# A change to a kernel

A Trainium2 kernel in raw Bass. Each change is traced through the code before it is run; then its result is given, and at the end why.

## The inputs

From the reference program:

~~~python
D_MODEL = 1024
BATCH = 1
SEQ = 512
DEPTH = 1
N_MIXERS = 2
N_HYENA_LAYERS = (DEPTH + N_MIXERS - 1) // N_MIXERS
N_NA_LAYERS = DEPTH // N_MIXERS
GRID_W = 64
RMS_EPS = 1e-6
HY_SHORT_CONV = 3
HY_EMB_DIM = 33
HY_N_BANDS = (HY_EMB_DIM - 1) // 2
HY_FILTER_WIDTH = 64
HY_FAST_DECAY_PCT = 0.3
HY_SLOW_DECAY_PCT = 1.5
HY_DECAY_TARGET = 1e-2
NA_HEADS = 16
NA_HEAD_DIM = D_MODEL // NA_HEADS
NA_KH = 8
NA_KW = 16
FFN_HIDDEN = -(-8 * D_MODEL // (3 * 256)) * 256
DEPTH_2 = 2
CHUNK = 64
N_MEM = 256
A_GROUPS = 4
A_GROUP_DIM = 128
A_WIDTH = A_GROUPS * A_GROUP_DIM
A_BLOCK = 128
FOX_HEADS = 8
FOX_HEAD_DIM = 64
FOX_WIDTH = FOX_HEADS * FOX_HEAD_DIM
Q_BLOCK = 128
POOL_WINDOWS = (2, 4, 8, 16)
POOL_GROUP_DIM = 128
POOL_WIDTH = len(POOL_WINDOWS) * POOL_GROUP_DIM
CONV_WIDTH = 512
CONV_K = 3
MIX_WIDTH = 1024
EVEN_IN = 2 * A_WIDTH + 3 * FOX_WIDTH + FOX_HEADS
ODD_IN = POOL_WIDTH + 3 * CONV_WIDTH
XA_HEADS = 4
XA_HEAD_DIM = 128
XA_WIDTH = XA_HEADS * XA_HEAD_DIM
def setup_inputs(seed=0):
    out = dict(first_inputs(seed))
    for name, value in second_inputs(seed + 1).items():
        if name != "x":
            out[name + "_2"] = value
    return out
def setup_inputs(seed=0):
    import zlib
    import numpy as np
    out = dict(_drawn_inputs(seed))
    spreads = {}
    factors = {'norm_ffn': 2.74,
     'hy_f_b1': 8.0,
     'hy_f_b2': 8.0,
     'hy_f_b3': 8.0,
     'hy_f_freq': 8.0,
     'g_xa_2': 8.0,
     'g_mem_2': 5.503,
     'xa_gq_2': 8.0,
     'xa_gk_2': 8.0,
     'e_g_qn_2': 6.017,
     'e_g_kn_2': 5.236,
     'o_s_pool_2': 2.932}
    for name, (base, spread) in spreads.items():
        noise = np.random.default_rng([zlib.crc32(name.encode()), seed]).standard_normal(out[name].shape)
        drawn = base * np.exp(spread * noise) if base else spread * noise
        out[name] = __import__('jax').numpy.asarray(drawn.astype(out[name].dtype))
    for name, factor in factors.items():
        out[name] = (out[name] * factor).astype(out[name].dtype)
    return out
~~~

## The kernel

This version passes the check below. Parts that the changes do not touch are left out, as marked.

~~~python
import math
from contextlib import ExitStack, contextmanager
import numpy as np
import concourse.bass as bass
from concourse import mybir
P = 128
T = 512
D = 1024
KT = D // P
TT = T // P
FF = -(-(8 * D) // (3 * 256)) * 256
FT = FF // P
M = 256
BLK = 2048
HALF_BLK = BLK // 2
BLK_HALVES = (slice(0, HALF_BLK), slice(HALF_BLK, BLK))
# ... lines 17 to 101 left out
    def __init__(self, sem, step=1):
        self.sem, self.step, self.n, self.i, self.per = sem, step, 0, None, 0
# ... lines 104 to 106 left out
    def next(self, k=1):
        self.n += k
        return self.value()
# ... lines 110 to 119 left out
def build(nc, ins, out):
# ... lines 121 to 143 left out
    w_raw = [at(f"w_raw{s}", [P, BLK]) for s in range(2)]
    w_hi = [at(f"w_hi{s}", [P, BLK], F32R) for s in range(2)]
    w_lo = [at(f"w_lo{s}", [P, BLK], F32R) for s in range(2)]
    a_at = base[0]
    a_hi = at("a_hi", [P, KT, T], F32R)
    a_lo = at("a_lo", [P, KT, T], F32R)
    tmp_at = base[0]
    tmp = [at(f"tmp{i}", [P, T]) for i in range(5)]
    rstd = at("rstd", [P, T])
    sumsq_at = base[0]
    sumsq = at("sumsq", [P, T])
# ... lines 155 to 199 left out
    tap_abs = tmp[3:5]
# ... lines 201 to 216 left out
    for half, start in enumerate((eo_at, a_at)):
# ... lines 218 to 298 left out
    yo_hi = put("yo_hi", [P, KT, T], F32R)
    yo_lo = put("yo_lo", [P, KT, T], F32R)
    o_tok = at("o_tok", [P, TT, D], offset=a_at)
    acc = ctx.enter_context(nc.psum_tensor("acc", [P, 4, 512], F32))
    aux = ctx.enter_context(nc.psum_tensor("aux", [P, 4, 512], F32))
# ... lines 304 to 310 stand in the diff
    acc_ready = sem("acc_ready")
    acc_free = sem("acc_free")
    aux_ready = sem("aux_ready")
    aux_free = sem("aux_free")
    act_input = sem("act_input")
    act_result = sem("act_result")
# ... lines 317 to 376 left out
    def _(pe):
        lo_seen, acc_freed, aux_freed = Count(w_lo_ready), Count(acc_free), Count(aux_free)
# ... lines 379 to 390 left out
        def open_aux(name=None):
            if n_aux[0] >= 4:
                pe.wait_ge(aux_free, aux_freed.next())
            mark[name] = n_aux[0]
            n_aux[0] += 1
            return aux[:, (n_aux[0] - 1) % 4, :]
        def aux_result(name):
            pe.wait_ge(aux_free, mark[name] + 1)
        def operand(k=1):
            pe.wait_ge(pe_input, inputs.next(k))
        def second_half():
            pe.wait_ge(w_lo_ready, lo_seen.next())
        def block_in(k, width, whole=False):
            if block_outs:
                pe.wait_ge(w_lo_ready, lo_seen.next(2 if whole else 1))
            else:
                lo_seen.next()
                pe.wait_ge(first_lo, 1)
            s = len(block_outs) % 2
            return [w[s][:, 0:k * width].rearrange("p (k c) -> p k c", k=k) for w in (w_hi, w_lo)]
# ... lines 411 to 416 left out
        def wide_block(r_hi, r_lo, kt=KT, outs=2, between=None, wait_from=KT, n=T, rows=P, name=None,
                       inside=None, each=None, low_from=KT):
            wh, wl = block_in(kt, rows * outs, whole=kt * rows * outs <= HALF_BLK)
            for o in range(outs):
                bank = open_acc((name, o))
                for k in range(kt):
                    if each and o == 0:
                        each(k)
                    if k >= wait_from and o == 0:
                        operand()
                    if k >= low_from and o == 0:
                        pe.wait_ge(c_lo_ready, k - low_from + 1)
                    if inside and o == 1 and k == kt // 2:
                        inside()
                    if o == 0 and k * rows * outs == HALF_BLK:
                        second_half()
                    cs = slice(o * rows, (o + 1) * rows)
                    last = exact(bank[0:rows, 0:n], wh[:, k, cs], wl[:, k, cs], r_hi[:, k, 0:n], r_lo[:, k, 0:n],
                                 k == 0, k == kt - 1)
                last.then_inc(acc_ready, 1)
                if between and o == 0:
                    between()
            block_done(outs)
        def token_blocks(l_hi, l_lo, tiles, name=None, between=None, inside=None):
            banks = []
            for b in range(2):
# ... lines 443 to 459 left out
                if between and b == 0:
                    between()
        def stats(sums=sumsq, wait=True):
# ... lines 463 to 482 left out
        def out_projection(r_hi, r_lo, ready=0, after_first=None, low_from=KT):
            for j in range(4):
                wide_block(r_hi, r_lo, wait_from=ready if j == 0 else KT, low_from=low_from if j == 0 else KT)
# ... lines 486 to 494 left out
                pe.wait_ge(sine_ready, j)
            plain(("layer", j), (fw1, fw2, fw3)[j][:, :], hbuf[0:64, :] if j else feat[:, :], rows=P if j == 2 else 64)
        pe.wait_ge(in_ident, 16)
        pe.wait_ge(in_gain, 16)
        transposes("gain", [row_a[0:8, :]])
# ... lines 500 to 505 stand in the diff
            pe.wait_ge(in_param, 16 * (len(PARAM_A) - 1 + len(PARAM_B) + len(PARAM_64)))
# ... lines 507 to 514 stand in the diff
                pe.wait_ge(in_half[half], 64)
            last_taps = (half, n) == (1, TT - 1)
            banks = [open_aux(("taps", half, n, r)) for r in range(2)]
            if last_taps:
                open_aux("spare")
            for r in range(2):
                rows = slice(64 * r, 64 * (r + 1))
# ... lines 522 to 528 stand in the diff
            operand()
            bank = open_aux("x roots")
            for t in range(TT):
                last = nc.tensor.matmul(bank[:, t * P:(t + 1) * P], small[:, 32 + t:33 + t].to_broadcast([P, P]), ident,
                                        start=True, stop=True)
# ... lines 534 to 543 stand in the diff
        def signal(half, in_acc):
            for t in range(TT):
                par, j = t // 2, t % 2
                transposes(("s", half, t), [s_t[:, 4 * half + ct, 256 * j:256 * (j + 1)]
                                            .rearrange("c (n two) -> c two n", two=2)[:, par, :] for ct in range(4)],
                           in_acc=in_acc)
        def tap_norms():
# ... lines 551 to 555 left out
            for h, sums in enumerate((sumsq, sq)):
# ... lines 557 to 560 left out
        def forward(what, half, f, in_acc, middle=None):
# ... lines 562 to 598 left out
        aux_result(("s", 0, TT - 1))
# ... lines 600 to 623 left out
        def swiglu(last=False):
            wide_block(a_hi, a_lo, inside=stats, wait_from=0)
            wide_block(a_hi, a_lo)
            with counted_loop(pe, FT // 2 - 1, {lo_seen: 4, acc_freed: 4}):
                for _ in range(2):
                    wide_block(a_hi, a_lo)
# ... lines 630 to 661 left out
        def even_sums():
            pe.wait_ge(acc_free, n_acc[0] - 2)
            stats_columns(sumsq, tmp[4])
# ... lines 665 to 684 left out
        wide_block(a_hi, a_lo, inside=even_sums, wait_from=0)
        wide_block(a_hi, a_lo, between=even_roots)
        pe.wait_ge(in_even, 16 * 4)
        transposes("w_sp", [w_sp[:, g, :] for g in range(4)])
        token_blocks(a_hi, a_lo, TT, name="g")
        wh, wl = block_in(KT, 8, whole=True)
        bank = open_acc("f")
        open_acc("f spare")
        for k in range(KT):
            last = exact(bank[0:8, :], wh[:, k, :], wl[:, k, :], a_hi[:, k, :], a_lo[:, k, :], k == 0, k == KT - 1)
        last.then_inc(acc_ready, 2)
        block_done(2)
        token_blocks(a_hi, a_lo, TT, name="q", inside=gmlps)
        def head_transposes(name, raw):
            pe.wait_ge(raw_scaled, 1 if name == "q" else 2)
            for i in range(PAIRS):
                transposes((name, i), [raw[:, t, i * P:(i + 1) * P] for t in range(TT)])
        token_blocks(a_hi, a_lo, TT, name="k", between=lambda: head_transposes("q", q_raw))
        token_blocks(a_hi, a_lo, TT, name="v", between=lambda: head_transposes("k", k_raw))
        operand()
        aux_result(("k", PAIRS - 1))
        assert n_acc[0] % 2 == 0
        def mixed_values(p):
            aux_result(("T", p, TT - 1, 1))
# ... lines 709 to 752 left out
        for o in range(2):
            cs = slice(o * P, (o + 1) * P)
            for k in range(KT - 1):
                if o == 0 and k >= 4:
                    aux_result(("O", k - 4))
# ... lines 758 to 770 left out
        def cross(layer):
# ... lines 772 to 775 left out
            def query_columns(first):
# ... lines 777 to 782 left out
                if first == 0:
                    for t in range(TT):
                        last = nc.tensor.matmul(bank[:, 8 + t:9 + t], sumsq[:, t * P:(t + 1) * P], ones[:, 0:1],
# ... lines 786 to 802 left out
            def mix(h):
                aux_result(("turned", layer, h, 1))
                if h == 0:
                    aux_result(("value", layer, 1))
# ... lines 807 to 812 left out
            aux_result(("mem", layer, 3))
            token_blocks(m_hi, m_lo, 2, name=("key", layer))
            wide_block(a_hi, a_lo, wait_from=0, name=("query", layer, 0))
            key_transposes()
            wide_block(a_hi, a_lo, name=("query", layer, 1), inside=lambda: query_columns(0))
            aux_result(("key", layer, 1))
# ... lines 819 to 850 left out
            def crossed(k, outs):
                aux_result(("mixed", layer, k))
# ... lines 853 to 867 left out
            wide_block(xo_hi, xo_lo, kt=4, outs=4)
        cross(0)
        swiglu()
        wide_block(a_hi, a_lo, inside=stats, wait_from=0)
        wide_block(a_hi, a_lo)
# ... lines 873 to 877 left out
        for j in range(2):
            wide_block(a_hi, a_lo)
            wide_block(a_hi, a_lo)
            if j == 0:
                pool_products(range(4))
            wide_block(a_hi, a_lo)
        out_projection(yo_hi, yo_lo, ready=4, after_first=lambda: memory_transposes(1))
        cross(1)
        swiglu(last=True)
    @block.vector
    def _(dve):
        V = nc.vector
        acc_done, acc_read = Count(acc_ready), Count(acc_free)
        aux_done, aux_read = Count(aux_ready), Count(aux_free)
# ... lines 892 to 908 left out
        def for_pe(ins):
            signal_with(ins, to_pe)
# ... lines 911 to 921 left out
        def take_aux():
# ... lines 923 to 925 left out
            return aux[:, (n_aux[0] - 1) % 4, :]
        def free_aux(ins, again=False):
            signal_with(ins, aux_read)
            if again:
                settle()
        def inverse_root(dst, src, n, scratch, psum, eps):
            half, t = scratch
            first = V.tensor_scalar(half, src, 0.5 / n, 0.5 * eps, ALU.mult, ALU.add)
            if psum:
                free_aux(first, again=True)
# ... lines 936 to 938 left out
        def newton(dst, half, t):
            step(V.tensor_scalar(dst.bitcast(I32), half.bitcast(I32), -0.5, float(0x5F3759DF - (1 << 22) - (1 << 31)),
                                 ALU.mult, ALU.add))
            for n_step in range(3):
                step(V.tensor_tensor(t, dst, dst, ALU.mult))
                step(V.tensor_tensor(t, t, half, ALU.mult))
                yield V.scalar_tensor_tensor(dst, t, 1.5, dst, ALU.subtract, ALU.mult)
# ... lines 946 to 948 left out
        NEWTON = (tmp[2][:, :], tmp[3][:, :])
        def stats():
            root(rstd[:, :], take_aux(), D, NEWTON)
        def halve(hi, lo, src, last=for_pe):
            last(V.tensor_tensor(lo, src, hi.bitcast(F32), ALU.subtract))
        def operand_low(k, gain):
            acted()
            for_pe(V.scalar_tensor_tensor(a_lo[:, k, :], x[:, k, :], gain, a_hi[:, k, :].bitcast(F32),
                                          ALU.mult, ALU.subtract))
        def squares_of(k, bank):
            acted()
            if k == 0:
                ins = V.tensor_copy(sumsq[:, :], bank)
            else:
                ins = V.tensor_tensor(sumsq[:, :], sumsq[:, :], bank, ALU.add)
            free_acc(ins, again=True)
        def add_square(k, sums, square, last=None):
            last = last or (for_pe if k == KT - 1 else step)
            if k == 0:
                last(V.tensor_copy(sums[:, :], square[:, :]))
            else:
                last(V.tensor_tensor(sums[:, :], sums[:, :], square[:, :], ALU.add))
# ... lines 971 to 973 left out
        def normed_sum(add, next_gain, after_second=None):
# ... lines 975 to 983 left out
                if k == 1 and after_second:
                    squares_of(*late.pop())
                    after_second()
            squares_of(*late.pop())
        step(V.memset(ones[:, :], 1.0))
# ... lines 989 to 1002 stand in the diff
            rows = P if j == 2 else 64
            h, turns = take_aux()[0:rows, :], kbuf[0:rows, :]
            step(V.tensor_scalar(h, h, par("hy_f_b%d" % (j + 1), rows=rows), par("hy_f_freq", rows=rows), ALU.add, ALU.mult))
            magic = 1.5 * 2.0 ** 23
            step(V.tensor_scalar(turns, h, 1.0 / (2 * math.pi), magic, ALU.mult, ALU.add))
# ... lines 1008 to 1011 left out
            free_aux(ins)
# ... lines 1013 to 1036 left out
        def taps(half, n):
# ... lines 1038 to 1050 left out
            signal_with(V.tensor_tensor(eo[:, 1, n, :], tap0[:, :], banks[1], ALU.subtract), pairs_formed)
        free_aux(V.tensor_copy(rstd[:, :], take_aux()), again=True)
# ... lines 1053 to 1062 left out
        def take_four(in_acc):
# ... lines 1064 to 1068 left out
            return acc if in_acc else aux
# ... lines 1070 to 1079 left out
        def signal(half, in_acc):
            banks = take_four(in_acc)
            for b in (slice(0, 2), slice(2, 4)):
                acted()
                free_two(V.tensor_tensor(s_lo[half][:, b, :], banks[:, b, :], s_hi[half][:, b, :].bitcast(F32), ALU.subtract),
                         in_acc)
        def filter_sums(f, in_acc):
            banks = take_four(in_acc)
            acted()
            V.tensor_tensor(g_pm[:, f, 1, :, :], banks[:, 0:2, :], odd_part[:, :, :], ALU.subtract)
# ... lines 1090 to 1092 left out
        def signal_sums(in_acc, last=for_act):
            banks = take_four(in_acc)
            acted()
            step(V.tensor_tensor(banks[:, 2:4, :], banks[:, 0:2, :], odd_part[:, :, :], ALU.subtract))
# ... lines 1097 to 1103 left out
        def products(half, f, in_acc):
            banks = acc if in_acc else aux
            raw = y_raw[half]
            if (half, f) != (0, 0):
                dve.wait_ge(g_summed, 2 * half + f)
            for sign in (1, 0):
# ... lines 1110 to 1114 left out
                V.tensor_tensor(re, prod[:, 0, :], banks[:, b + 1, :], ALU.subtract)
# ... lines 1116 to 1123 left out
            V.tensor_tensor(raw[:, f, :], prod[:, 0, :], banks[:, 3, :], ALU.add)
            for_act(V.tensor_tensor(raw[:, 2 + f, :], prod[:, 1, :], banks[:, 2, :], ALU.add))
            V.tensor_tensor(raw[:, 4 + f, :], prod[:, 0, :], banks[:, 3, :], ALU.subtract)
            free_two(V.tensor_tensor(raw[:, 6 + f, :], prod[:, 1, :], banks[:, 2, :], ALU.subtract), in_acc)
        def by_parity(ap):
            return ap.rearrange("p (n two) -> p two n", two=2)
        def gated(half, ct, in_acc):
# ... lines 1131 to 1133 left out
            (free_acc if in_acc else free_aux)(V.tensor_tensor(by_parity(s_t[:, k, :]), bank, by_parity(x0[:, k, :]), ALU.mult))
# ... lines 1135 to 1142 left out
        dve.wait_ge(aux_free, mark["norms"] + 1)
        filter_sums(0, True)
        step(V.reciprocal(small[:, 32:40], small[:, 32:40]))
        for n in (2, 3):
            dve.wait_ge(eo_hi_ready, TT + n + 1)
            for hi, lo, j in ((e_hi, e_lo, 0), (o_hi, o_lo, 1)):
                V.tensor_tensor(lo[1][:, n, :], eo[:, j, n, :], hi[1][:, n, :].bitcast(F32), ALU.subtract)\
# ... lines 1150 to 1160 left out
        signal_sums(True, last=step)
# ... lines 1162 to 1164 left out
        V.tensor_tensor(y_lo[1][:, ts, :], y_raw[1][:, ts, :], y_hi[1][:, ts, :].bitcast(F32), ALU.subtract)\
# ... lines 1166 to 1178 left out
        def hidden_pair(first):
            for j in range(2):
                free_acc(V.tensor_tensor(tmp[j][:, :], take_acc(), rstd[:, :], ALU.mult))
            for j in range(2):
                acted()
                free_acc(V.tensor_tensor(tmp[2 + j][:, :], take_acc(), rstd[:, :], ALU.mult), again=True)
                for_act(V.tensor_tensor(tmp[2 + j][:, :], tmp[2 + j][:, :], tmp[j][:, :], ALU.mult))
            for j in range(2):
                acted()
                halve(h_hi[:, first + j, :], h_lo[:, first + j, :], tmp[2 + j][:, :])
# ... lines 1189 to 1194 left out
        def final_residual():
# ... lines 1196 to 1198 left out
            for k in range(KT):
# ... lines 1200 to 1202 left out
                if late:
                    squares_of(*late.pop())
                    add_square(k - 1, tmp[4], tmp[(k - 1) % 2], last=step)
# ... lines 1206 to 1209 left out
            add_square(k, tmp[4], tmp[k % 2], last=step)
            free_acc(V.tensor_tensor(sumsq[:, :], sumsq[:, :], bank, ALU.add), again=True)
        swiglu(final_residual)
        sums, s12, rcol, eps_of = small[:, 52:60], small[:, 48:52], small[:, 40:44], small[:, 76:80]
        free_aux(V.tensor_copy(sums, take_aux()[:, 0:8]), again=True)
# ... lines 1215 to 1366 left out
        def cross(layer):
# ... lines 1368 to 1381 left out
            def query_low(i):
                bank = take_acc()
                acted()
                free_acc(V.tensor_tensor(xq_lo[:, i, :], bank, xq_hi[:, i, :].bitcast(F32), ALU.subtract))
            for i in range(2):
                query_low(i)
            for m in range(2):
# ... lines 1389 to 1391 left out
                free_aux(V.scalar_tensor_tensor(xk_lo[:, :, ms], heads(bank), key_gain, xk_hi[:, :, ms].bitcast(F32),
                                                ALU.mult, ALU.subtract))
            query_low(2)
            def columns(first):
# ... lines 1396 to 1406 left out
                for n_step in range(3):
                    step(V.tensor_tensor(t, half, y, ALU.mult))
                    step(V.tensor_tensor(t, t, y, ALU.mult))
                    ins = V.scalar_tensor_tensor(y, t, 1.5, y, ALU.subtract, ALU.mult)
                    (free_aux if n_step == 2 else step)(ins)
# ... lines 1412 to 1429 left out
            def turned_low(h):
                for j in range(2):
# ... lines 1432 to 1434 left out
                    ins = V.tensor_tensor(xpt_lo[h % 2][:, :, js], bank.rearrange("p (m q) -> p m q", m=2),
                                          xpt_hi[h % 2][:, :, js].bitcast(F32), ALU.subtract)
                    step(ins) if h == 0 else free_aux(ins)
            def value_low(m):
                acted()
                ins = V.scalar_tensor_tensor(xv_lo[:, m, :], value_banks[m], small[:, 20 + m:21 + m],
                                             xv_hi[:, m, :].bitcast(F32), ALU.mult, ALU.subtract)
                if m == 0:
                    free_aux(ins)
                else:
                    ins.then_inc(aux_free, 3)
                    aux_read.next(3)
                    newest[0] = aux_read
            def mixed_low(h):
                bank = take_aux()
                acted()
                halve(xo_hi[:, h, :], xo_lo[:, h, :], bank, last=free_aux)
# ... lines 1452 to 1483 left out
        for g, w in enumerate((2, 4, 8, 16)):
# ... lines 1485 to 1493 left out
            for_pe(V.tensor_tensor(pooled[g][:, :], pooled[g][:, :], zp[0][:, 16:], ALU.subtract))
        def gated_conv_in(j):
            for e in range(2):
                free_acc(V.tensor_tensor(hd[e][:, :], take_acc(), rstd[:, :], ALU.mult), again=True)
            for e in range(2):
                free_acc(V.tensor_tensor(tmp[e][:, :], take_acc(), rstd[:, :], ALU.mult), again=True)
                step(V.tensor_tensor(xg[e][:, 2:], tmp[e][:, :], hd[e][:, :], ALU.mult))
        def gated_conv_out(j):
            for e in range(2):
                i = 2 * j + e
                t0 = tmp[e][:, :]
# ... lines 1505 to 1509 left out
            for e in range(2):
                ins = V.tensor_tensor(tmp[2 + e][:, :], take_acc(), tmp[e][:, :], ALU.mult)
                free_acc(ins)
            for e in range(2):
                acted()
                halve(yo_hi[:, 4 + 2 * j + e, :], yo_lo[:, 4 + 2 * j + e, :], tmp[2 + e][:, :])
        for j in range(2):
            gated_conv_in(j)
            if j == 0:
                for g in range(4):
                    bank = take_aux()
                    acted()
                    ins = V.scalar_tensor_tensor(yo_lo[:, g, :], bank, par("o_s_pool_2", g), yo_hi[:, g, :].bitcast(F32),
                                                 ALU.mult, ALU.subtract)
                    free_aux(ins)
# ... lines 1525 to 1527 left out
        def last_residual():
            def add(k):
                free_acc(V.tensor_tensor(x[:, k, :], x[:, k, :], take_acc(), ALU.add))
            def turned_out(k):
                free_aux(V.tensor_copy(o_tok[:, :, k * P:(k + 1) * P], take_aux().rearrange("p (t c) -> p t c", t=TT)))
# ... lines 1533 to 1542 left out
    def _(act):
        S = nc.scalar
        evac, results, steps, inputs = Count(acc_free), Count(act_result), Count(act_step), Count(act_input)
        outs_done, passed = Count(acc_ready), Count(w_passed)
        raw = [Count(r, 16) for r in raw_ready]
        n_split = [0]
        def split_next():
            b = n_split[0]
            if b >= len(block_outs):
                return
            act.wait_ge(raw_ready[b % 2], raw[b % 2].next())
            if b >= 2:
                outs = block_outs[b - 2]
                if outs:
                    act.wait_ge(acc_ready, outs_done.next(outs))
                else:
                    act.wait_ge(w_passed, passed.next())
            for half in BLK_HALVES:
                S.activation(w_hi[b % 2][:, half], w_raw[b % 2][:, half], ACT.Copy).then_inc(w_hi_ready, 1)
            n_split[0] += 1
# ... lines 1563 to 1571 left out
        def new_x(k, gain, also=None):
# ... lines 1573 to 1575 left out
            result(S.activation(a_hi[:, k, :], x[:, k, :], ACT.Copy, scale=gain))
            if also:
                also(k)
            result(S.activation(bank, x[:, k, :], ACT.Square))
        def residual(gain, blocks=4, per=2, after_second=None):
            for b in range(blocks):
                for k in range(per * b, per * (b + 1)):
                    new_x(k, par(*gain(k)))
                    if k == per * (b + 1) - 1:
                        split_next()
                    if k == 1 and after_second:
                        after_second()
        act.dma_start(ca[:, 0:P], ins["const_a"][:, 0:P]).then_inc(in_ident, 16)
        act.dma_start(row_a[0:8, :], ins["norm_mix"].rearrange("a (r c) -> (a r) c", c=P)).then_inc(in_gain, 16)
        def sine(j):
            act.wait_ge(aux_free, mark[("layer", j)] + 1)
# ... lines 1592 to 1607 stand in the diff
            if n == 0:
                act.wait_ge(in_half[half], 64)
                step(S.activation(decay[:, :, :], decay[:, :, :], ACT.Abs))
            for r in range(2):
                ins_ = S.activation(window[r][:, :], decay[:, r, :], ACT.Exp, scale=c("negt", 1, n))
            result(ins_)
        def even_odd_hi(half, n):
            S.activation(e_hi[half][:, n, :], eo[:, 0, n, :], ACT.Copy)
            S.activation(o_hi[half][:, n, :], eo[:, 1, n, :], ACT.Copy).then_inc(eo_hi_ready, 1)
        def tap_halves(half, n):
# ... lines 1618 to 1622 left out
            S.activation(tap_abs[1][:, :], aux[:, last % 4, :], ACT.Abs)                .then_inc(aux_free, 3 if (half, n) == (1, TT - 1) else 2)
# ... lines 1624 to 1627 left out
        for b in range(12):
            j, part = b // 3, b % 3
            for e in range(2):
                if e:
                    if b == 0:
                        split_next()
# ... lines 1634 to 1642 left out
            if 0 < b < 11:
                split_next()
            if b in TAPS_AFTER:
                windows(*TAPS_AFTER[b])
        def banks_of(name):
# ... lines 1648 to 1651 left out
            return aux
        def freed(name):
            if name in acc_mark:
                act.wait_ge(acc_free, acc_mark[name] + 1)
            else:
                act.wait_ge(aux_free, mark[name] + 1)
        def signal(half):
            for part in range(2):
# ... lines 1660 to 1664 left out
                result(S.activation(s_hi[half][:, b, :], banks[:, b, :], ACT.Copy))
        def skips(half):
            for ct in range(4):
                k = 4 * half + ct
                S.activation(s_t[:, k, :], s_t[:, k, :], ACT.Copy, scale=par("hy_skip", k))
        def odd_copy(what, half, f):
            banks = banks_of((what, half, f, 3))
            result(S.activation(odd_part[:, :, :], banks[:, 2:4, :], ACT.Copy))
        def filter_copy(half, f, in_acc):
# ... lines 1674 to 1676 left out
            S.activation(g_pm[:, f, 0, :, :], banks[:, 0:2, :], ACT.Copy).then_inc(acc_free if in_acc else aux_free, 2)
# ... lines 1678 to 1680 left out
            S.activation(odd_part[:, :, :], banks[:, 2:4, :], ACT.Copy).then_inc(acc_free if in_acc else aux_free, 2)
        def spectrum_high(half, f):
            given()
            for odd in range(2):
# ... lines 1685 to 1687 left out
                S.activation(y_hi[half][:, ts, :], y_raw[half][:, ts, :], ACT.Copy).then_inc(y_hi_ready, 1)
        def gated_high(half, ct):
            freed(("y", half, ct))
            k = 4 * half + ct
            ins_ = S.activation(c_hi[:, k, :], s_t[:, k, :], ACT.Copy)
# ... lines 1693 to 1698 left out
        S.activation(small[:, 32:40], aux[:, mark["norms"] % 4, 0:8], ACT.Copy).then_inc(aux_free, 4)
# ... lines 1700 to 1705 left out
        split_next()
# ... lines 1707 to 1720 left out
        for k in range(KT):
            n = mark[("x again", k)]
            act.wait_ge(aux_ready, n + 1)
            S.activation(x[:, k, :], aux[:, n % 4, :], ACT.Copy).then_inc(aux_free, 1)
        spectrum_high(1, 0)
        split_next()
        spectrum_high(1, 1)
        for half in range(2):
            for ct in range(4):
                if (half, ct) == (1, 3):
                    split_next()
# ... lines 1732 to 1734 left out
        def hidden_pair(first):
            for j in range(2):
                if j:
                    split_next()
                evacuated()
                result(S.activation(tmp[j][:, :], tmp[j][:, :], ACT.Silu))
            for j in range(2):
                if j:
                    split_next()
                evac.next()
                given()
                result(S.activation(h_hi[:, first + j, :], tmp[2 + j][:, :], ACT.Copy))
        def swiglu(each):
            hidden_pair(0)
            before = n_split[0]
            with counted_loop(act, FT // 2 - 1, {raw[0]: 1, raw[1]: 1, outs_done: 4, evac: 4, inputs: 2}) as i:
                hidden_pair(2 * i + 2)
            n_split[0] = before + 2 * (FT // 2 - 1)
            for pair in range(4):
                split_next()
                split_next()
                for k in (2 * pair, 2 * pair + 1):
                    each(k)
                split_next()
        def final_square(k):
            S.activation(tmp[k % 2][:, :], x[:, k, :], ACT.Square, scale=par("norm_final", k))
# ... lines 1761 to 1767 left out
        split_next()
        for i in range(4):
            if i == 3:
                split_next()
            evacuated()
            S.activation(u_t[:, i, :], tmp[i][:, :], ACT.Gelu_apprx_tanh)
        S.activation(ident_r[:, :], ident, ACT.Copy)
        for i, scale in ((0, 0.0), (1, 1.0), (2, 0.0)):
            S.activation(masks[:, i * P:(i + 1) * P], c("mask", P) if scale else ident, ACT.Copy, scale=scale)
        act.wait_ge(in_even, 16 * 4)
        S.activation(sel_r[:, :], sel_raw[:, :], ACT.Copy)
        split_next()
        for t in range(TT):
            if t == TT - 1:
                split_next()
# ... lines 1783 to 1786 left out
            result(S.activation(tmp[t][:, :], g_tok[:, t, :], ACT.Square))
        evac.next(TT)
        given()
        for t in (2, 3):
            for g in range(4):
                v = g_tok[:, t, g * P:(g + 1) * P]
                ins_ = S.activation(v, v, ACT.Copy, scale=row_small[:, 16 + 4 * t + g:17 + 4 * t + g])
            ins_.then_inc(g_scaled, 1)
        split_next()
        given()
        evac.next(2)
        step(S.activation(tmp[4][0:8, :], gate[:, :], ACT.Abs))
        step(S.activation(gate_log[:, :], tmp[4][0:8, :], ACT.Exp, scale=-1.0))
        result(S.activation(gate_log[:, :], gate_log[:, :], ACT.Ln, bias=1.0))
        def spatial_high(g):
            act.wait_ge(aux_free, mark[("gmlp", g)] + 1)
            result(S.activation(ye_hi[:, g, :], u_t[:, g, :], ACT.Copy))
        def raw_squares(name, raw, first, end):
            for t in range(first, end):
                n = acc_mark[(name, t)]
                act.wait_ge(acc_ready, n + 1)
                result(S.activation(tmp[t][:, :], acc[:, n % 4, :], ACT.Square))
                act.wait_ge(acc_free, n)
                S.activation(raw[:, t, :], acc[:, n % 4, :], ACT.Copy).then_inc(acc_free, 1)
        def heads_high(name, hi, gain):
            for i in range(PAIRS):
                n = mark[(name, i)]
                act.wait_ge(aux_ready, n + 1)
                result(S.activation(hi[:, i, :], aux[:, n % 4, :], ACT.Copy, scale=gain))
        spatial_high(0)
        spatial_high(1)
        split_next()
# ... lines 1819 to 1821 left out
        split_next()
        spatial_high(3)
        heads_high("q", q_hi, small[:, 1:2])
        split_next()
        raw_squares("k", k_raw, 0, 4)
        evac.next(2 * TT)
        split_next()
        heads_high("k", k_hi, par("e_g_kn_2"))
        split_next()
        for t in range(TT):
            n = acc_mark[("v", t)]
            act.wait_ge(acc_ready, n + 1)
            for j in range(2):
                ins_ = S.activation(one_of_pair(v_hi, t, j), by_pair(acc[:, n % 4, :])[:, :, j, :], ACT.Copy,
# ... lines 1836 to 1840 left out
        for what, p, qt in FOX_PE + [("O", PAIRS - 1, 0)]:
            n = P * (qt + 1)
            if (what, p) == ("O", PAIRS - 1):
                split_next()
# ... lines 1845 to 1852 left out
            elif what == "T":
                for j in range(1 if qt < 2 else 2):
                    m = mark[("T", p, qt, j)]
                    act.wait_ge(aux_ready, m + 1)
                    result(S.activation(turned(pt_hi, p, qt, j), from_bank(aux[:, m % 4, :], qt), ACT.Copy))
            else:
                m = mark[("O", p)]
                act.wait_ge(aux_ready, m + 1)
                result(S.activation(ye_hi[:, 4 + p, :], aux[:, m % 4, :], ACT.Copy))
        def load_memory(layer):
            act.dma_start(mem[:, :, :], ins["mem_2"][0].rearrange("(m p) d -> p m d", p=P)).then_inc(in_mem[layer], 16)
        def memory(layer):
            act.wait_ge(in_mem[layer], 16)
            for m in range(2):
                ins_ = S.activation(xq_hi[:, 2 * m:2 * m + 2, :].rearrange("p a b -> p (a b)"), mem[:, m, :], ACT.Square,
                                    accum_out=small[:, 22 + m:23 + m])
            result(ins_)
            for j in range(4):
                n = mark[("mem", layer, j)]
                act.wait_ge(aux_ready, n + 1)
                for e in range(2):
                    k = 2 * j + e
                    ins_ = S.activation(m_hi[:, k, :], aux[:, n % 4, e * M:(e + 1) * M], ACT.Copy,
# ... lines 1876 to 1879 left out
        def cross(layer):
# ... lines 1881 to 1884 left out
            def aux_bank(name):
                n = mark[name]
                act.wait_ge(aux_ready, n + 1)
                return aux[:, n % 4, :]
            def query(i):
                bank = acc_bank((("query", layer, i // 2), i % 2))
                S.activation(sq_xq[:, i, :], bank, ACT.Square).then_inc(sq_ready, 1)
                result(S.activation(xq_hi[:, i, :], bank, ACT.Copy))
            def exponentials(h, parts=(0, 1)):
                for j in parts:
# ... lines 1895 to 1897 left out
                    if h >= 2:
                        for e in range(2):
                            c, m = 4 * h + 2 * j + e, 2 * i + e
                            shifted = S.activation(small[:, 88 + m:89 + m], small[:, 128 + m:129 + m], ACT.Copy,
# ... lines 1902 to 1909 left out
            def turned_high(h):
                for j in range(2):
                    bank = aux_bank(("turned", layer, h, j))
                    result(S.activation(xpt_hi[h % 2][:, :, j * M:(j + 1) * M], bank.rearrange("p (m q) -> p m q", m=2), ACT.Copy))
            def mixed_high(h):
                result(S.activation(xo_hi[:, h, :], aux_bank(("mixed", layer, h)), ACT.Copy))
            split_next()
            for m in range(2):
                result(S.activation(tmp[m][:, :], acc_bank((("key", layer), m)), ACT.Square))
            split_next()
            query(0)
            query(1)
            split_next()
            for m in range(2):
                bank = aux_bank(("key", layer, m))
                result(S.activation(xk_hi[:, :, m * P:(m + 1) * P], bank.rearrange("p (h c) -> p h c", h=XH), ACT.Copy,
# ... lines 1926 to 1929 left out
            split_next()
            exponentials(1)
            split_next()
# ... lines 1933 to 1935 left out
            for m in range(2):
                act.wait_ge(values_ready, 2 * layer + m + 1)
                result(S.activation(xv_hi[:, m, :], aux[:, mark[("value", layer, m)] % 4, :], ACT.Copy,
# ... lines 1939 to 1945 left out
            split_next()
# ... lines 1947 to 1953 left out
        split_next()
        split_next()
        evac.next(4)
        for j in range(2):
            split_next()
            split_next()
            evac.next(4)
            if j == 0:
                for g in range(4):
                    n = mark[("pool", g)]
                    act.wait_ge(aux_ready, n + 1)
                    result(S.activation(yo_hi[:, g, :], aux[:, n % 4, :], ACT.Copy, scale=par("o_s_pool_2", g)))
            for e in range(2):
                if e and j == 0:
                    split_next()
                evacuated()
                result(S.activation(yo_hi[:, 4 + 2 * j + e, :], tmp[2 + e][:, :], ACT.Copy))
            if j:
                split_next()
# ... lines 1973 to 1977 left out
    def _(pool):
        hi_seen = Count(w_hi_ready)
        def lo_half(s):
            for half in BLK_HALVES:
                pool.wait_ge(w_hi_ready, hi_seen.next())
                nc.gpsimd.tensor_tensor(w_lo[s][:, half], w_raw[s][:, half], w_hi[s][:, half].bitcast(F32), ALU.subtract)\
                    .then_inc(w_lo_ready, 1)
        def add_taps(half, n):
            pool.wait_ge(aux_free, mark[("taps", half, n, 1)] + 1)
            sums = (sumsq, sq)[half]
# ... lines 1988 to 1992 left out
                nc.gpsimd.tensor_tensor(sums[:, :], sums[:, :], tap_abs[1][:, :], ALU.add).then_inc(tap_sum, 1)
        def even_odd_lo(half, n):
            pool.wait_ge(eo_hi_ready, eo_seen.next())
            for hi, lo, j in ((e_hi, e_lo, 0), (o_hi, o_lo, 1)):
                nc.gpsimd.tensor_tensor(lo[half][:, n, :], eo[:, j, n, :], hi[half][:, n, :].bitcast(F32), ALU.subtract)\
# ... lines 1998 to 2006 stand in the diff
                half, n = TAPS_AFTER[b - 1]
                add_taps(half, n)
                if half == 0:
                    even_odd_lo(0, n)
            if b < 11:
                lo_half(b % 2)
        def spectrum_low(half, f):
            for odd in range(1 if (half, f) == (1, 1) else 2):
                ts = slice(4 * odd + f, 4 * odd + 4, 2)
                pool.wait_ge(y_hi_ready, y_seen.next())
                nc.gpsimd.tensor_tensor(y_lo[half][:, ts, :], y_raw[half][:, ts, :], y_hi[half][:, ts, :].bitcast(F32),
                                        ALU.subtract).then_inc(y_lo_ready, 1)
        def filter_sums(half, f, freed, marks):
            pool.wait_ge(freed, marks[("G", half, f, 3)] + 1)
            nc.gpsimd.tensor_tensor(g_pm[:, f, 1, :, :], g_pm[:, f, 0, :, :], odd_part[:, :, :], ALU.subtract)
# ... lines 2022 to 2029 left out
        filter_sums(1, 0, aux_free, mark)
# ... lines 2031 to 2035 left out
        for ct in range(4):
            k = 4 + ct
            pool.wait_ge(c_hi_ready, ct + 1)
            nc.gpsimd.tensor_tensor(c_lo[:, k, :], s_t[:, k, :], c_hi[:, k, :].bitcast(F32), ALU.subtract).then_inc(c_lo_ready, 1)
        lo_half(1)
        def lo_blocks(first, end):
# ... lines 2042 to 2044 left out
            if end - first > 1:
                with counted_loop(pool, (end - first) // 2, {hi_seen: 4}):
# ... lines 2047 to 2076 left out
    def _(sp):
        lo_seen = Count(w_lo_ready)
        def load(src, k):
            s = n_blocks[0] % 2
            if n_blocks[0] >= 2:
                sp.wait_ge(w_lo_ready, lo_seen.next(2))
                if n_blocks[0] == 2:
                    sp.wait_ge(first_lo, 1)
            dst = w_raw[s][:, 0:k * src.shape[-1]].rearrange("p (k c) -> p k c", k=k) if k > 1 else w_raw[s][:, :]
            sp.dma_start(dst, src).then_inc(raw_ready[s], 16)
# ... lines 2087 to 2152 left out
        for k in range(KT):
            sp.wait_ge(aux_free, mark[("out", k)] + 1)
# ... lines 2155 to 2173 left out
~~~

## The check

Each version is built for the chip and then run in the instruction-level simulator with its race detector on. The run must end, and the outputs must be finite and agree with the reference within bounds. A version can fail by a data race, a semaphore race, a deadlock, NaN or inf, wrong values, a read of memory that it has not written, or a refusal by the build. The simulator fills memory that was never written with NaN and refuses most reads of bytes that still belong to an earlier tile.

## Change 1, to the kernel above

~~~diff
--- before.py
+++ after.py
@@ -304,7 +304,7 @@
     def sem(name):
         return ctx.enter_context(nc.semaphore(name))
     raw_ready = [sem(f"raw_ready{s}") for s in range(2)]
-    first_lo = sem("first_lo")
+    first_lo, x_squares, x_summed = sem("first_lo"), sem("x_squares"), sem("x_summed")
     w_hi_ready = sem("w_hi_ready")
     w_lo_ready = sem("w_lo_ready")
     w_passed = sem("w_passed")
@@ -500,6 +500,8 @@
         def x_transposes(k):
             if k % 2 == 0:
                 pe.wait_ge(in_x[k // 2], 16)
+            if k >= 4:
+                pe.wait_ge(x_squares, k - 3)
             transposes(("x", k), [x_tok[:, t, k * P:(k + 1) * P] for t in range(TT)])
         def parameters():
             pe.wait_ge(in_const, 16)
@@ -507,8 +509,12 @@
             transposes("param", [row_a[:, :], row_b[0:NCOL - P, :]])
             pe.wait_ge(in_filter, 16 * 5)
             layer(0)
-        for k in range(3):
+        for k in range(4):
             x_transposes(k)
+        def x_tile(k):
+            if k and k + 3 < KT:
+                x_transposes(k + 3)
+            aux_result(("x", k))
         def taps(half, n):
             if n == 0:
                 pe.wait_ge(sine_ready, 3)
@@ -522,7 +528,7 @@
                 nc.tensor.matmul(banks[r], h3[rows, n * P:(n + 1) * P], f_wout[rows, :], start=True, stop=True)\
                     .then_inc(aux_ready, 2 if last_taps and r else 1)
         def x_stats():
-            aux_result(("x", KT - 1))
+            pe.wait_ge(x_summed, KT - 1)
             stats_columns(sumsq)
             parameters()
         def x_roots():
@@ -534,10 +540,10 @@
             last.then_inc(aux_ready, 1)
         for b in range(12):
             between = {0: x_stats, 1: lambda: layer(1)}.get(b)
-            each = (lambda k: x_transposes(k + 3) if k + 3 < KT else None) if b == 0 else None
+            each = x_tile if b == 0 else None
             if b - 1 in TAPS_AFTER:
                 between = lambda b=b: taps(*TAPS_AFTER[b - 1])
-            wide_block(a_hi, a_lo, between=between, wait_from=0 if b == 0 else KT, each=each,
+            wide_block(a_hi, a_lo, between=between, each=each,
                        inside=x_roots if b == 0 else None)
             if b == 2:
                 layer(2)
@@ -989,14 +995,16 @@
         free_aux(V.tensor_copy(param[:, 0:8], take_aux()[:, 0:8]), again=True)
         first = BLK_HALVES[0]
         for k in range(KT):
-            if k == 2:
+            if k == 1:
                 dve.wait_ge(w_hi_ready, 1)
                 V.tensor_tensor(w_lo[0][:, first], w_raw[0][:, first], w_hi[0][:, first].bitcast(F32), ALU.subtract)\
                     .then_inc(first_lo, 1)
             bank, gain = take_aux(), par("norm_mix", k)
             acted()
-            for_pe(V.scalar_tensor_tensor(a_lo[:, k, :], bank, gain, a_hi[:, k, :].bitcast(F32), ALU.mult, ALU.subtract))
-            add_square(k, sumsq, tmp[k % 2], last=free_aux)
+            free_aux(V.scalar_tensor_tensor(a_lo[:, k, :], bank, gain, a_hi[:, k, :].bitcast(F32), ALU.mult, ALU.subtract))
+        dve.wait_ge(x_squares, KT)
+        dve.wait_ge(x_summed, KT - 2)
+        V.tensor_tensor(sumsq[:, :], sumsq[:, :], tmp[(KT - 1) % 2][:, :], ALU.add).then_inc(x_summed, 1)
         root(small[:, 32:36], take_aux()[:, 0:TT], D, (small[:, 48:52], small[:, 52:56]), last=for_pe)
         free_aux(V.tensor_copy(param[:, :], take_aux()[:, 0:NCOL]), again=True)
         def layer_argument(j):
@@ -1592,16 +1600,20 @@
             rows = P if j == 2 else 64
             S.activation((h3 if j == 2 else hbuf)[0:rows, :], hbuf[0:rows, :], ACT.Sin).then_inc(sine_ready, 1)
         for k in range(KT):
-            if k == 2:
-                split_next()
+            if k in (1, 2):
+                half = BLK_HALVES[k - 1]
+                if k == 1:
+                    act.wait_ge(raw_ready[0], raw[0].next())
+                S.activation(w_hi[0][:, half], w_raw[0][:, half], ACT.Copy).then_inc(w_hi_ready, 1)
             n = mark[("x", k)]
             act.wait_ge(aux_ready, n + 1)
-            if k >= 2:
-                act.wait_ge(aux_free, n - 1)
-            S.activation(tmp[k % 2][:, :], aux[:, n % 4, :], ACT.Square)
             if k == 0:
                 act.wait_ge(aux_free, n)
             result(S.activation(a_hi[:, k, :], aux[:, n % 4, :], ACT.Copy, scale=par("norm_mix", k)))
+            if k >= 3:
+                act.wait_ge(x_summed, k - 2)
+            S.activation((tmp[k % 2] if k else sumsq)[:, :], aux[:, n % 4, :], ACT.Square).then_inc(x_squares, 1)
+        n_split[0] = 1
         split_next()
         sine(0)
         def windows(half, n):
@@ -1998,9 +2010,15 @@
                     .then_inc(eo_ready, 1)
         steps, eo_seen = Count(pool_step), Count(eo_hi_ready)
         second = BLK_HALVES[1]
-        pool.wait_ge(w_hi_ready, hi_seen.next(2))
-        nc.gpsimd.tensor_tensor(w_lo[0][:, second], w_raw[0][:, second], w_hi[0][:, second].bitcast(F32), ALU.subtract)\
-            .then_inc(w_lo_ready, 2)
+        for k in range(1, KT - 1):
+            pool.wait_ge(x_squares, k + 1)
+            if k > 1:
+                pool.wait_ge(x_summed, k - 1)
+            nc.gpsimd.tensor_tensor(sumsq[:, :], sumsq[:, :], tmp[k % 2][:, :], ALU.add).then_inc(x_summed, 1)
+            if k == 1:
+                pool.wait_ge(w_hi_ready, hi_seen.next(2))
+                nc.gpsimd.tensor_tensor(w_lo[0][:, second], w_raw[0][:, second], w_hi[0][:, second].bitcast(F32),
+                                        ALU.subtract).then_inc(w_lo_ready, 2)
         lo_half(1)
         for b in range(12):
             if b - 1 in TAPS_AFTER:
~~~

### Trace

1. The hunks in order.
 - Semaphores `x_squares` and `x_summed` are added.
 - PE `x_transposes` gains a wait on `x_squares` for k >= 4.
 - Four x transposes are opened up front, and `x_tile` replaces the lambda in `each`.
 - `x_stats` waits on `x_summed` instead of the last x bank.
 - `wide_block` for block 0 loses `wait_from=0`.
 - DVE frees each x aux bank on the `a_lo` instruction, loses `add_square` and gains one final add into `sumsq`. `first_lo` moves to k = 1.
 - ACT splits block 0 by hand at k = 1 and 2, and computes Square after `a_hi`, into `sumsq` or `tmp[k % 2]`.
 - Pool adds squares 1 to 6 and does the second low half inside that loop.

2. Bank numbers. "gain" is opened first. On the printed lines it is n = 0, so x k takes n = k+1 and bank (k+1) % 4. x0 to x3 are n = 1 to 4. x3 reuses bank 0, and `open_aux` waits for `aux_free` 1, the gain copy. `x_tile(1)` opens x4 (n = 5, bank 1) after `aux_free` 2 (DVE's a_lo 0) and `x_squares` 1 (square 0). `x_tile(4)` opens x7 (n = 8, bank 0) after `aux_free` 5 (x3) and `x_squares` 4 (square 3). Every PE write therefore follows both readers of the old contents. k = 1 to 4 open x4 to x7, and k = 5 to 7 open none, so each tile is transposed once.

3. Does PE read `a_hi` and `a_lo` too early now that `operand()` is gone from this block? `each(k)` calls `aux_result(("x", k))`, which waits for `aux_free` mark+1. That increment is on the DVE instruction writing `a_lo[:, k]`, which follows `acted()`, hence `a_hi[:, k]`. Eight `for_pe` increments are removed and eight `operand()` waits are removed, so the later `operand()` in `x_roots` still matches `root(..., last=for_pe)`.

4. Pool sums. k = 1 waits `x_squares` 2, so square 0 in `sumsq` and square 1 in `tmp[1]` exist; it raises `x_summed` to 1. k = 4 waits `x_squares` 5 and `x_summed` 3. k = 6 waits `x_squares` 7 and `x_summed` 5, and raises it to 6. The operands are in SBUF, which Pool may access. DVE waits `x_squares` 8 and `x_summed` 6, adds `tmp[1]` (square 7), and makes it 7. PE waits `KT - 1` = 7. Two engines increment `x_summed`, but DVE's increment comes after its wait for all six of Pool's, so no wait can be met by a different increment.

5. Reuse of `tmp`. Square 2 is the first write of `tmp[0]` in this loop, since square 0 goes to `sumsq`. Square 3 overwrites `tmp[1]` after `x_summed` 1, the add of square 1. Square 4 overwrites `tmp[0]` after 2. Square 7 waits for 5, the add of square 5 from `tmp[1]`. The last DVE add completes before PE's stats and therefore before `root`. These buffers are ordered.

6. Block 0 split. ACT k = 1 waits `raw_ready[0]` 16 and writes the first half, giving `w_hi_ready` 1; k = 2 writes the second, giving 2. DVE at k = 1 waits for 1 and sets `first_lo`. Pool after its first add waits for 2 and adds 2 to `w_lo_ready`. `n_split[0] = 1` makes the next `split_next` treat block 1. PE's `second_half` falls at k = 4 (4*256 = 1024) and waits for 2. The counts agree with the old ones.

7. Could these waits form a cycle? ACT 3 needs Pool 1, which needs only squares 0 and 1. Pool then needs the second w_hi half, which ACT 2 issues before its own aux wait. PE's first block needs `first_lo`, which needs DVE 0 and ACT 1, both fed by transposes already issued. x7 needs square 3, which needs `x_summed` 1. No cycle appears.

8. `x_stats` no longer waits for the last x bank. Stats open n = 9 in bank 1 (old x4), and `open_aux` requires `aux_free` 6. `x_summed` 7 follows all eight squares, so ACT's readers are finished for this bank and for the following parameter banks. This closes.

9. ACT and DVE on one bank. The old ACT order was Square of `aux[:, n % 4, :]`, then `result(... a_hi ...)`. DVE's `acted()` then came after both ACT reads of that bank. The new order is `result(S.activation(a_hi[:, k, :], aux[:, n % 4, :], ...))`, a possible `x_summed` wait, then Square on the same `aux[:, n % 4, :]`. DVE waits only `acted()`, then reads `bank` in `V.scalar_tensor_tensor(a_lo[:, k, :], bank, gain, ...)`. What orders the Square read against that DVE read? `x_squares` is awaited by PE, by Pool, and by DVE only after the loop. ACT has no `aux_free` wait in the loop except at k = 0, for the gain bank. Nothing orders the two.

10. Trip k = 0: a_hi reads bank 1 and signals; ACT starts Square on bank 1 while DVE starts `a_lo[:, 0]` on bank 1, over all 128 partitions. For k = 3 the `x_summed` wait may delay Square, but that is Pool's progress and not an order against DVE. The Trainium skill's PSUM page states that ScalarE and VectorE on one bank and quadrant collide, reads against reads included, and that the hardware does not arbitrate. No write is involved, so a detector that looks only for conflicting writes would not report it; the check does name PSUM bank conflicts.

11. Does the passing code order its shared-bank reads? `query` takes Square before the signalling Copy. `signal` signals per part, on separate banks. The old x loop put Square first. Wherever both sides are printed, ACT finishes with a bank before DVE starts on it. The `pairs_formed` wait on ACT's side is left out. No printed passing line relies on an overlapping read pair.

12. Weighing. Values, counters, buffer reuse and progress all close. The one open access is ACT's Square beside DVE's `a_lo` read of the same aux bank, met at k = 0 on nearly every schedule. The forecast is a PSUM bank conflict reported as a race. The doubt is whether two reads of one bank are reported; if not, the version should pass.

Verdict before the run: it fails with a data race (chance of passing: 45 in 100).

### Result

The version failed with a data race.

~~~text
PsumBankConflict: PSUM bank conflict (core 0): DVE READ(aux) and the earlier Activation READ(aux) both use PSUM bank 5, partitions 0-31, and nothing orders them: the earlier instruction is Activation instruction #4 and engine DVE is only synchronized with Activation instructions through #3.
Prior Instruction I-9997 : ACT Activation out=[dt.float32@sumsq_68_set:[[512, 128], [1, 512]]] in=[dt.float32@aux_set+512:[[2048, 128], [1, 512]], 0, 1, 0] func=ActivationFunctionType.Square  update:S[x_squares]++1
Current Instruction I-7257 : DVE TensorScalarPtr wait:S[act_result]>=1 out=[dt.float32r@a_lo_61_set:[[4096, 128], [1, 512]]] in=[dt.float32@aux_set+512:[[2048, 128], [1, 512]], dt.float32@param_50_set:[[254, 128], [1, 1]], dt.float32@a_hi_60_set:[[4096, 128], [1, 512]]] op0=AluOpType.mult reverse0=False op1=AluOpType.subtract reverse1=False apply_transpose=False is_tensor_scalar_addr=False is_scalar_tensor_tensor=True is_tensor_tensor_scan=False negate_second_output=False  update:S[aux_free]++1
~~~

## Trying a fix

Steps 9 and 10 found it: the message's Activation #4 is Square 0 from `aux_set+512` into `sumsq`; DVE's `a_lo` reads that bank after `act_result` 1, which covers only Activation #3. Waiting for `x_squares` k + 1 on DVE supplies the order and keeps `a_hi` first.

~~~diff
--- before.py
+++ after.py
@@ -1001,4 +1001,5 @@
                     .then_inc(first_lo, 1)
             bank, gain = take_aux(), par("norm_mix", k)
+            dve.wait_ge(x_squares, k + 1)
             acted()
             free_aux(V.scalar_tensor_tensor(a_lo[:, k, :], bank, gain, a_hi[:, k, :].bitcast(F32), ALU.mult, ALU.subtract))
~~~

Square k alone raises `x_squares` to k + 1, so all eight shared banks are covered. The new risk is a cycle: from k = 3 Square waits for `x_summed`, but Pool's adds need only squares and the two `w_hi` halves, which ACT issues at k = 1 and 2, never `a_lo`. Counts are untouched, since the wait adds no increment. What remains is a second fault hidden in left-out lines, such as an earlier user of the `sumsq` bytes. Chance of passing: 87 in 100.

The patched version passed the check.

The run confirms that the patch cures the conflict; it was not run on a chip. "all eight shared banks are covered" is false: eight tiles share the four banks of `aux`. "never `a_lo`" holds for direct waits only: from k = 4, square k needs x k in a reused bank, which PE writes only after DVE's `a_lo` k - 4. That `a_lo` is an earlier one, so no cycle arises. The overlap of DVE's `a_lo` with Square on one bank is given up, and from k = 3 `a_lo` also waits, through Square, for Pool's add. PE's `x_squares` wait and DVE's wait for `KT` after the loop are now redundant.

## Why change 1 failed

The rule that decides is on the Trainium skill's PSUM page: two engines on one bank and quadrant collide, reads against reads included, with `PSUM_COLLISION` and mostly wrong data. Before the change ACT issued Square first and `a_hi` last, so the increment that `acted()` awaits followed both reads of the bank. A chip would be harmed if the two reads overlap in time (not run).

The trace in hindsight. The cause was reached in steps 9 and 10. One step has false words: step 10 says "the check does name PSUM bank conflicts", but the check as printed names data races and other faults, not bank conflicts. The doubt kept in steps 10 and 12, whether two reads are reported, is settled by the message: they are. Recounted, the banks (n = k+1, x0 in bank 1 of `aux`, offset 512), the `x_summed` total of 7 and the `tmp` reuse hold, and the patched version passed with all of them unchanged. The reported bank 5 is consistent with `aux` following the four banks of `acc`. Step 2 rests on the gain's n = 0, and step 11 says that one wait was left out.

To carry over. When a change reorders two reads of one PSUM bank on an engine, check that the other engine waits for an increment that follows the last of them, whether on the old semaphore or on a second one as in the patch, because reads by two engines in one bank and quadrant collide as well.
